# A change to a kernel

A Trainium2 kernel in raw Bass. Each change is traced through the code before it is run; then its result is given, and at the end why.

## The inputs

From the reference program:

~~~python
D_MODEL = 1024
BATCH = 1
SEQ = 512
DEPTH = 1
LRU_WIDTH = 1024
LRU_BLOCKS = 16
LRU_BLOCK_W = LRU_WIDTH // LRU_BLOCKS
CONV_WIDTH = 4
LRU_C = 8.0
HEAD_DIM = 64
N_Q_HEADS = 16
N_KV_HEADS = 4
Q_PER_KV = N_Q_HEADS // N_KV_HEADS
ATTN_WIDTH = N_Q_HEADS * HEAD_DIM
KV_WIDTH = N_KV_HEADS * HEAD_DIM
WINDOW = 128
BLOCK = 128
ROPE_THETA = 10000.0
D_FF = 2816
MACARON_SCALE = 0.5
NORM_EPS = 1e-6
MASK_VALUE = -1e30
IN_WIDTH = 2 * LRU_WIDTH + ATTN_WIDTH + 2 * KV_WIDTH + 2 * D_MODEL
IN_SPLITS = (
    LRU_WIDTH,
    2 * LRU_WIDTH,
    2 * LRU_WIDTH + ATTN_WIDTH,
    2 * LRU_WIDTH + ATTN_WIDTH + KV_WIDTH,
    2 * LRU_WIDTH + ATTN_WIDTH + 2 * KV_WIDTH,
    2 * LRU_WIDTH + ATTN_WIDTH + 2 * KV_WIDTH + D_MODEL,
)
DEPTH_2 = 2
GRID_W = 64
CTX_LEN = 256
N_EVEN = (DEPTH_2 + 1) // 2
N_ODD = DEPTH_2 // 2
EPS = 1e-6
FOURIER_GROUPS = 4
FOURIER_GROUP_DIM = 128
FOURIER_WIDTH = FOURIER_GROUPS * FOURIER_GROUP_DIM
CONV_GROUPS = 4
CONV_WIDTH_2 = 512
CONV_K = 3
def setup_inputs(seed=0):
    out = dict(first_inputs(seed))
    for name, value in second_inputs(seed + 1).items():
        if name != "x":
            out[name + "_2"] = value
    return out
def setup_inputs(seed=0):
    import zlib
    import numpy as np
    out = dict(_drawn_inputs(seed))
    spreads = {}
    factors = {'lru_b_a': 8.0,
     'lru_b_x': 8.0,
     'attn_sinks': 4.373,
     'ffn2_post_g': 2.977,
     'ctx_2': 4.66,
     'b_mod_2': 4.467,
     'norm_mix_g_2': 6.726,
     'norm_ffn_g_2': 35.295,
     'q_norm_g_2': 64.0,
     'k_norm_g_2': 64.0,
     'sink_logit_2': 8.0,
     'b_router_g_2': 64.0,
     'b_router_e_2': 64.0}
    for name, (base, spread) in spreads.items():
        noise = np.random.default_rng([zlib.crc32(name.encode()), seed]).standard_normal(out[name].shape)
        drawn = base * np.exp(spread * noise) if base else spread * noise
        out[name] = __import__('jax').numpy.asarray(drawn.astype(out[name].dtype))
    for name, factor in factors.items():
        out[name] = (out[name] * factor).astype(out[name].dtype)
    return out
~~~

## The kernel

This version passes the check below. Parts that the changes do not touch are left out, as marked.

~~~python
from contextlib import ExitStack
import numpy as np
import concourse.bass as bass
from concourse import mybir
F32 = mybir.dt.float32
F32R = mybir.dt.float32r
I32 = mybir.dt.int32
U32 = mybir.dt.uint32
ACT = mybir.ActivationFunctionType
ALU = mybir.AluOpType
AX = mybir.AxisListType
P = 128
D = 1024
KT = D // P
S = 512
C = 256
SC = S + C
# ... lines 18 to 23 left out
NE = 32
NG = 4
EF = 512
MB = 64
NBMAX = -(-2 * SC // MB) + NE
TABW = NBMAX + 1
# ... lines 30 to 37 left out
XBR, QT, KV, VT, GA, GATE, GL, PL, PA, OUT1 = 0, 8, 16, 18, 20, 28, 36, 44, 52, 60
# ... lines 39 to 61 left out
    rounds, loads, plan, at = 1, 0, {}, {"w": 0, "d": 0}
# ... lines 63 to 72 left out
CONSTS = [("ident", 128), ("ones", 128), ("swap1", 128), ("swap2", 128), ("headsum", 128), ("before", 128),
          ("mask1", 256), ("mask2", 384), ("eps", 1), ("half", 1), ("gdesc", NG), ("edesc", NE), ("head", 4 * P), ("of_head", 32), ("tri_lt", NE), ("tri_le", NE), ("count", max(TABW, MB)), ("spread", MB), ("tok", 2 * TT), ("thr", 16)]
DFT = [("cs_d", 2 * P), ("c_ctx", 2 * C), ("s_ctx", 2 * C), ("c_lat", 4 * S), ("s_lat", 4 * S)]
def offsets(fields):
    at, out = 0, {}
# ... lines 78 to 84 left out
def program(nc, d):
    ctx = ExitStack()
    with ctx:
        def sb(name, shape, dt=F32):
            return ctx.enter_context(nc.sbuf_tensor(name, shape, dt))
        def sem(name):
            return ctx.enter_context(nc.semaphore(name))
# ... lines 92 to 102 left out
        w_low = [sb(f"w_low{s}", [P, SLOT], F32R) for s in range(2)]
        u_split = sb("u_split", [P, KT * SC], F32R)
        u_high = u_split[:, 0:KT * S].rearrange("p (k t) -> p k t", k=KT)
        u_low = sb("u_low", [P, KT, S], F32R)
        w_high = sb("w_high", [P, 2, PIECE], F32R)
        act_high = sb("act_high", [P, FT, S], F32R)
        act_low = sb("act_low", [P, FT, S], F32R)
        sb("big_rest", [P, BIG - 2 * FT * S])
        tabs_split = sb("tabs_split", [P, 4, S], F32R)
        cxt = cxt_s[:, :].rearrange("p (k t) -> p k t", k=KT)
        lat = sb("lat", [P, KT, S])
        vecs = sb("vecs", [P, VEC_N])
        consts = sb("consts", [P, CONST_N])
        mod = sb("mod", [P, 2, 6, KT, 2])
        amod = sb("amod", [P, 2, 2, 2, KT])
        half_g = sb("half_g", [P, 2, KT])
        lam8 = sb("lam8", [P, 8, KT])
        small = sb("small", [P, 96])
        rs = sb("rs", [P, SC])
        tmp = sb("tmp", [P, 4, S])
# ... lines 123 to 184 left out
        ac = part(24 * SC, [TT, 2 * P])
        u2_low = u_split[:, :].rearrange("p (k t) -> p k t", k=KT)
        y_at = 16 * SC - FT * S
        y_low = flat[1][:, y_at:y_at + KT * SC].rearrange("p (k t) -> p k t", k=KT)
        u2_high = y_low
        y_high = flat[0][:, 0:KT * SC].rearrange("p (k t) -> p k t", k=KT)
        ring_at = 24 * SC - FT * S, FT * S - PIECE
        assert TT * 2 * P >= PIECE and 24 * SC + TT * 2 * P + DFT_AT["c_lat"][0] <= FT * S + ring_at[1]
        even_ring = [flat[1][:, a:a + PIECE] for a in ring_at]
        ffn_ring = [w_high[:, h, :] for h in range(2)]
        dft = part(24 * SC + TT * 2 * P, [DFT_AT["c_lat"][0]])
        csd = dft[:, 0:2 * P]
        c_ctx = dft[:, 2 * P:2 * P + 2 * C].rearrange("p (l t) -> p l t", l=2)
        s_ctx = dft[:, 2 * P + 2 * C:2 * P + 4 * C].rearrange("p (l t) -> p l t", l=2)
        c_lat = ar_f[:, 0:4 * S].rearrange("p (l t) -> p l t", l=4)
        s_lat = tmp[:, :, :]
        sq_out = part(m0_at + 2 * D, [KT, S])
        assert att2 <= FT * S and KT * SC <= ring_at[0]
        h_high, h_low = flat[1][:, 0:KT * SC].rearrange("p (k t) -> p k t", k=KT), u2_low
        wslot = [part(2048 * c, [2048]) for c in range(6)]
        wside = [v[:, 0:2048] for v in slot] + [ar_f[:, c * 2048:(c + 1) * 2048] for c in range(2)] + \
            [v[:, :, :].rearrange("p a t -> p (a t)") for v in (tabs, tmp)]
        m0 = 6 * 2048
        xg = part(m0, [D])
        xT = part(m0 + D, [KT, MB])
        hsil = part(m0 + D + EF, [EF])
        hmul = part(m0 + 2 * D, [EF])
        hT = part(m0 + 2 * D + EF, [EF // P, MB])
        ysb = part(m0 + 2 * D + EF + 256, [D])
        scal = part(m0 + 3 * D + 256 + EF, [12, TT])
        third_at = m0 + 3 * D + 256 + EF + 12 * TT
        wthird = [ar_u[:, c * 2048:(c + 1) * 2048] for c in (0, 2, 1)] + [part(third_at + c * 2048, [2048]) for c in range(3)]
        wsets = [wslot, wside, wthird]
        rotated = 10
        assert m0 == m0_at
        yrows = [[part((2 * t + x) * D, [D]) for x in range(2)] for t in range(TT)]
        row_bufs = [xg] + [part(third_at + n * D, [D]) for n in range(2)] + [part(m0 + D, [D])]
        rt = third_at + 2 * D
        lg = part(rt, [TT, ROUTE])
        lgT = part(m0 + D, [SC])
        ge = part(rt + 216, [TT, NG])
        gsel = part(rt + 240, [TT, NG])
        ecand = part(rt + 264, [TT, NE])
        elog = part(rt + 456, [TT, NE])
        oh = [part(rt + 648 + 192 * n, [TT, NE]) for n in range(2)]
        choices = part(rt + 648, [2, TT, NE])
        both = part(rt + 1032, [TT, NE])
        picked = part(rt + 1032, [2, TT, NE])
        rank = part(rt + 1224, [TT, NE])
        over = part(rt + 1416, [TT, NE])
        wr = part(rt + 1608, [KT, ROUTE])
        nbb = part(rt + 1968, [P])
        cmpb = part(rt + 2096, [TABW + 1])
        col = part(rt + 2096 + TABW + 1, [8])
        pos_f = part(rt + 2200, [2, 2, TT])
        place = part(rt + 2200 + 4 * TT, [2, TT])
        at_place = part(m0 + D, [2 * TT, P])
        in_block = part(m0 + D + 2 * TT * P, [2 * TT, TABW])
        used, tab_f = (part(rt + 2200 + 6 * TT + TABW * n, [TABW]) for n in range(2))
# ... lines 244 to 250 stand in the diff
        bank += [ctx.enter_context(nc.psum_tensor(f"bank{i}", [P, 512], F32)) for i in range(4, 8)]
        loaded, vecs_loaded, x_loaded = sem("loaded"), sem("vecs_loaded"), [sem(f"x_loaded{n}") for n in range(4)]
        small_loaded, dft_loaded = sem("small_loaded"), sem("dft_loaded")
        wload = [sem(f"wload{s}") for s in range(2)]
        full = [sem(f"full{j}") for j in range(4)]
        free = [sem(f"free{j}") for j in range(4)]
        phase_done = sem("phase_done")
        mod_load = [sem(f"mod_load{h}") for h in range(2)]
        mod_done, crow_loaded, crow_ready, tabs_loaded = (sem(n) for n in ("mod_done", "crow_loaded", "crow_ready", "tabs_loaded"))
        an_ready, lat_ready, vh_ready, v_ready = (sem(n) for n in ("an_ready", "lat_ready", "vh_ready", "v_ready"))
        sqk_ready, pair_ready, pair_summed = (sem(n) for n in ("sqk_ready", "pair_ready", "pair_summed"))
        sqd_ready, acc_ready = (sem(n) for n in ("sqd_ready", "acc_ready"))
        silu_ready, scaled_ready = sem("silu_ready"), sem("scaled_ready")
        sq_ready, ssum_ready, std_ready, u_ready = (sem(n) for n in ("sq_ready", "ssum_ready", "std_ready", "u_ready"))
        cond_ready, cxt_loaded, csq_ready = sem("cond_ready"), sem("cxt_loaded"), sem("csq_ready")
        wh_ready, wh_used, wl_ready = sem("wh_ready"), sem("wh_used"), sem("wl_ready")
        mh_ready, mu_ready, mx_ready = (sem(n) for n in ("mh_ready", "mu_ready", "mx_ready"))
        un_ready, ah_ready, act_ready = (sem(n) for n in ("un_ready", "ah_ready", "act_ready"))
        xc_ready, roped = sem("xc_ready"), sem("roped")
        lin_full, lin_free = sem("lin_full"), sem("lin_free")
        gx_ready, decay_ready, msq_ready, mult_ready = (sem(n) for n in ("gx_ready", "decay_ready", "msq_ready", "mult_ready"))
        rcol_full, rcol_ready = sem("rcol_full"), sem("rcol_ready")
        gate_ready = sem("gate_ready")
        rope_full, rope_free = sem("rope_full"), sem("rope_free")
        qsq_ready, qsum_full, qstd_ready, qn_ready = (sem(n) for n in ("qsq_ready", "qsum_full", "qstd_ready", "qn_ready"))
        qrec_ready, qspread_full = sem("qrec_ready"), sem("qspread_full")
        s_full, s_evac, max_ready = (sem(n) for n in ("s_full", "s_evac", "max_ready"))
        exp_ready, t_full, t_evac = (sem(n) for n in ("exp_ready", "t_full", "t_evac"))
        rec_ready, rec_full, rec_copied, o_full, o_evac = (sem(n) for n in ("rec_ready", "rec_full", "rec_copied", "o_full", "o_evac"))
        ac_full, ac_ready, dft_full = (sem(n) for n in ("ac_full", "ac_ready", "dft_full"))
        mrg_ready = sem("mrg_ready")
        routing = {n: sem(n) for n in ("lg_full", "lg_copied", "exps_in", "exps", "routed", "route_sums", "expert", "table",
                                       "xt_tr", "xt_cp", "xt_out", "y_last", "got0", "got1", "sum_ready", "sum_tr", "sum_read")}
        moe = [routing | {n: sem(f"{n}_{l}") for n in
                          ("gathered", "xt_full", "xt_ready", "gate_full",
                           "up_full", "sg_ready", "h_ready", "htp_full", "ht_ready", "y_ready", "y_written",
                           "w2_done")} for l in range(2)]
        mload = [[sem(f"mload{g}_{l}") for g in range(3)] for l in range(2)]
# ... lines 289 to 295 stand in the diff
        def loads(l, b, g):
            if b % 3 == 0:
                return mload[l][g], 32 * (b // 3 + 2)
            if b % 3 == 1:
                return sload[l][g], 32 * (b // 3 + 2)
            return tload[g], 32 * ((rotated // 3) * l + b // 3 + 1)
        ROUTED = "onehot", "nblk", "cmp"
        ROUTE_SUMS = "logits", "counts", "ranks", "starts", "exp_row", "tab_full"
        def routed(l, step):
            return (len(ROUTED) + 2 * TT) * l + ROUTED.index(step) + 1
        def placed(l, n):
            return (len(ROUTED) + 2 * TT) * l + len(ROUTED) + n
        def route_sum(l, step):
            return len(ROUTE_SUMS) * l + ROUTE_SUMS.index(step) + 1
        EARLY_ROWS = 4
        class Phase:
            def __init__(self, eng):
                self.eng, self.n = eng, 0
            def end(self):
                self.n += 1
                self.eng.drain().then_inc(phase_done, 1)
                self.eng.wait_ge(phase_done, 4 * self.n)
        UNITS = 4 * KT
        Y_ORDER = [0, 4, 5, 1, 6, 7, 2, 3]
        R_EO, L_EO, W_EO = plan["even_out"][0], plan["even_out"][1], PIECES_BEFORE["even_out"]
        HALVES = [slice(h * PIECE, (h + 1) * PIECE) for h in range(2)]
        def in_ring(p):
            return flat[0][:, FT * S - (4 - p) * PIECE:FT * S - (3 - p) * PIECE] if p in (2, 3) else even_ring[p % 2]
        R_EI, L_EI, W_EI = plan["even_in"][0], plan["even_in"][1], PIECES_BEFORE["even_in"]
        STREAMS = (0, 0, S), (1, S, C)
        def out_ring(p):
            return hx[:, 0:PIECE] if p == 0 else even_ring[p % 2]
        def unit(second, U):
            n, kv, i = U // 8, U // 4 % 2, U % 4
            lo, hi = max(n - 1, 0), (min(n + 1, LT - 1) if second else n) + 1
            return 4 * kv + i, n, kv, lo, hi, (lo - n + 1) * P, hi - lo + (2 if second else 0)
        def turned(second, U, g=0):
            return (UNITS if second else 0) + sum(-(-2 * unit(second, u)[6] // 4) for u in range(U)) + g
        HEAD_TILES = [kt2[:, x, a:b] for x in range(2) for a, b in ((0, S), (S, SC))] + [qt2[:, x, :] for x in range(KT)]
        ROTATED = [0, 2] + list(range(4, 4 + KT))
        NORMS = f[0:8, 4:7, :]
        R_QKV, L_QKV, W_QKV = plan["qkv"][0], plan["qkv"][1], PIECES_BEFORE["qkv"]
        SQ_DONE = 2 * KT
        def width(T):
            return HEAD_TILES[T].shape[1]
        def qkv_ring(p):
            return flat[1][:, KT * SC + p % 4 * PIECE:KT * SC + (p % 4 + 1) * PIECE]
        def ffn_piece(q):
            if q < 4 * GU_ROUNDS:
                j = q % 4
                return j // 2, slice((j % 2) * PIECE, (j % 2 + 1) * PIECE), q % 4
            T, p = divmod(q - 4 * GU_ROUNDS, DOWN_PIECES)
            return T % 2, slice(p * PIECE, min((p + 1) * PIECE, SLOT)), q % 4
        def ring_of(p):
            return p if p < 4 else p % 2
        def piece_at(p):
            return p % 4 // 2, slice((p % 2) * PIECE, (p % 2 + 1) * PIECE)
        R_MIX, W_MIX = plan["mixer"][0], PIECES_BEFORE["mixer"]
        ATT_STEPS = 3 * (UNITS + 3)
        R_WO, L_WO, W_WO = plan["wo"][0], plan["wo"][1], PIECES_BEFORE["wo"]
# ... lines 356 to 366 left out
        def _(sp):
# ... lines 368 to 373 left out
            def stream(name, its, first=0):
                r0, l0, c0 = plan[name]
                with sp.Fori(first, its) as i:
                    for s in range(2):
                        sp.wait_ge(full[2 * s + 1], r0 + i)
                        sp.dma_start(slot[s][:, 0:CHUNK],
                                     d["w"][bass.ds(c0 + 2 * i + s, 1)].rearrange("a p n -> (a p) n")).then_inc(wload[s], 16)
            def stream_down(name):
                r0, l0, c0 = plan[name]
                with sp.Fori(0, 2) as i:
                    for t in range(4):
# ... lines 385 to 389 left out
                        sp.dma_start(slot[s][:, :],
                                     d["wd"][bass.ds(c0 + 4 * i + t, 1)].rearrange("a p n -> (a p) n")).then_inc(wload[s], 16)
            def stream_paired(name, its):
                r0, l0, c0 = plan[name]
                with sp.Fori(0, its) as i:
                    for s in range(2):
# ... lines 396 to 398 left out
                        sp.dma_start(slot[s][:, 0:CHUNK],
                                     d["w"][bass.ds(c0 + 2 * i + s, 1)].rearrange("a p n -> (a p) n")).then_inc(wload[s], 16)
            def stream_experts(l):
# ... lines 402 to 406 left out
                def load(c, e, n=0, wanted=None):
                    dst = wsets[n][c].rearrange("p (k f) -> p k f", k=4 if c < 4 else 2)
                    src = (w1, w3, w2)[c // 2][bass.ds(e + l * NE, 1), c % 2].rearrange("e p k f -> (e p) k f")
                    sp.dma_start(dst, src, cond=wanted).then_inc((mload[l], sload[l], tload)[n][GROUP[c]], 16)
                def block_of(b, done, n=0):
                    e = sp.value_load(exp_i[0:1, bass.ds(b, 1)], min_val=0, max_val=NE - 1)
# ... lines 413 to 438 left out
                last = sp.value_load(exp_i[0:1, TABW:TABW + 1], min_val=15, max_val=NBMAX - 1)
                pairs = sp.value_load(exp_i[0:1, TABW + 1:TABW + 2], min_val=2, max_val=NBMAX // 2 - rotated // 2)
# ... lines 441 to 458 left out
                for b in range(3, rotated):
                    block_of(b, b - 2, b % 3)
                block_of(rotated, rotated - 2, 1)
                block_of(rotated + 1, rotated, 0)
                with sp.Fori(1, pairs) as i:
                    block_of(2 * i + rotated, 2 * i + rotated - 1, 1)
                    block_of(2 * i + rotated + 1, 2 * i + rotated, 0)
                with sp.Fori(2 * pairs + rotated, last + 1) as b:
                    block_of(b, b, 1)
                sp.wait_ge(q["gate_full"], last + 1)
# ... lines 469 to 482 left out
            for t in range(LT):
                sp.wait_ge(moe[1]["sum_read"], TT + t + 1)
                sp.dma_start(d["out"][:, :, t * P:(t + 1) * P], lat[:, :, t * P:(t + 1) * P]).then_inc(stored, 16)
            sp.wait_ge(stored, 16 * LT)
        @block.tensor
        def _(pe):
            phase = Phase(pe)
            norms = [0]
            def split_products(out, piece, low, high, ready, first, last, free_piece=True, low_ready=None):
                n = len(high)
                for k in range(n):
                    if ready:
                        ready(k)
# ... lines 496 to 501 left out
                for k in range(n):
                    mm = nc.tensor.matmul(out, piece[1][k], high[k], start=False, stop=(last and k == n - 1))
# ... lines 504 to 512 left out
            def opening(J, r0, w0, piece):
# ... lines 514 to 518 left out
                for k in range(KT):
                    pe.wait_ge(v_ready, KT * J + k + 1)
                    last = k == KT - 1
                    for j in range(3):
# ... lines 523 to 525 left out
                        if last:
                            mm.then_inc(wh_used, 1)
                        if j < 2:
                            mm = nc.tensor.matmul(bank[j][:, :], wl[k], uh[k], start=False, stop=last)
                            if last:
# ... lines 531 to 539 left out
            def gate_up(n, J):
# ... lines 541 to 552 left out
                with pe.Fori(1, GU_ROUNDS) as i:
                    for j in range(4):
                        tile(j, w0 + j + 1 + i * 4, r0 + i)
            def split_round(name, i, w0, parts, ready, rings=ffn_ring, js=range(4)):
                r0, _, _ = plan[name]
                for j in js:
# ... lines 559 to 562 left out
                    split_products(bank[j][:, :], piece, *parts[j], ready[j], True, True).then_inc(full[j], 1)
            def split_dense(name, its, w0, parts, ready, rings=ffn_ring):
                with pe.Fori(0, its) as i:
                    split_round(name, i, w0, parts, ready, rings)
            def down(n):
                r0, _, _ = plan[f"down{n}"]
                w0 = PIECES_BEFORE[n]
                with pe.Fori(0, 2) as i:
# ... lines 571 to 589 left out
            def both_opening(w0, r0, ring, high, low0):
# ... lines 591 to 593 left out
                for k in range(KT):
                    pe.wait_ge(mu_ready, low0 + k + 1)
                    at, first, last = slice(k * P, (k + 1) * P), k == 0, k == KT - 1
                    for h in range(2):
# ... lines 598 to 600 left out
                        if last:
                            mm.then_inc(wh_used, 1)
                        for st, a, n in STREAMS:
                            mm = nc.tensor.matmul(bank[2 * h + st][:, 0:n], w_low[0][:, HALVES[h]][:, at], high[:, k, a:a + n],
                                                  start=False, stop=last)
                            if last:
# ... lines 607 to 692 left out
            def moe_layer(l):
# ... lines 694 to 705 left out
                def rows(t):
# ... lines 707 to 711 left out
                for t in range(EARLY_ROWS):
                    rows(t)
# ... lines 714 to 718 left out
                nc.tensor.matmul(bank[3][:, 0:nt * NE], const("before"), flat_both, start=True, stop=False)
# ... lines 720 to 727 left out
                for t in range(EARLY_ROWS, nt):
                    rows(t)
# ... lines 730 to 736 left out
                lo, hi = slice(0, MB), slice(MB, 2 * MB)
                def spread_x(b, part, fetched):
                    pe.wait_ge(q["gathered"], 16 * fetched)
                    nc.tensor.matmul(bank[2][:, 0:MB], xg[part, 0:D:KT], ident[part, part], start=True, stop=True)
                    for k in range(1, KT):
                        tr = nc.tensor.transpose(bank[2][:, k * MB:(k + 1) * MB], xg[part, k:D:KT], ident[part, part])
# ... lines 743 to 763 left out
                def out(b, held, first=False):
                    w, landed = held
                    pe.wait_ge(q["ht_ready"], b + 1)
                    if not first:
                        pe.wait_ge(q["y_ready"], b)
# ... lines 769 to 776 left out
                def spread_h(b):
                    pe.wait_ge(q["h_ready"], b + 1)
                    nc.tensor.matmul(bank[6][:, 0:MB], hmul[hi, 0:EF:EF // P], ident[hi, hi], start=True, stop=True)
                    for k in range(1, EF // P):
                        tr = nc.tensor.transpose(bank[6][:, k * MB:(k + 1) * MB], hmul[hi, k:EF:EF // P], ident[hi, hi])
                    tr.then_inc(q["htp_full"], 1)
                pe.wait_ge(q["expert"], l + 1)
                last = pe.value_load(exp_i[0:1, TABW:TABW + 1], min_val=15, max_val=NBMAX - 1)
                pairs = pe.value_load(exp_i[0:1, TABW + 1:TABW + 2], min_val=2, max_val=NBMAX // 2 - rotated // 2)
# ... lines 786 to 791 left out
                for b in range(rotated):
                    block(b, rotating(b), (hi, lo)[b % 2], (b + 1) // 2 + 1, b == 0)
                with pe.Fori(0, pairs) as i:
                    block(2 * i + rotated, in_side(i + 5), hi, i + rotated // 2 + 1)
                    block(2 * i + rotated + 1, in_main(i + 6), lo, i + rotated // 2 + 2)
                with pe.Fori(pairs + rotated // 2, last + 1 - pairs - rotated // 2) as n:
                    block(n + pairs + rotated // 2, in_side(n), lo, n + 2)
# ... lines 799 to 850 left out
            def mixer_tile(t, lo, hi, ready=None):
# ... lines 852 to 855 left out
                for n in range(2 * KT):
# ... lines 857 to 859 left out
                    if ready and n % 2 == 0:
                        ready(n // 2)
# ... lines 862 to 931 left out
            with pe.Fori(1, 4) as i:
# ... lines 933 to 1098 left out
        def _(act):
            phase = Phase(act)
            norms = [0]
            def squares(src, u, a=0, last=True, after=None):
                for k in range(KT):
# ... lines 1104 to 1106 left out
                    if last:
# ... lines 1108 to 1118 left out
            def junction(J, g, high_of, ready, from_x=False):
                for k in range(KT):
# ... lines 1121 to 1124 left out
                    nc.scalar.activation(high_of(k), lat[:, k, :], ACT.Copy, scale=g[:, k:k + 1]).then_inc(ready, 1)
# ... lines 1126 to 1235 left out
                nc.scalar.activation(u_high[:, x:x + 4, at], f[:, x:x + 4, at], ACT.Copy).then_inc(mh_ready, 1)
            def att_rows(second, G):
                N = (UNITS // 4 if second else 0) + G
                act.wait_ge(rec_full, 2 * N + 1)
                nc.scalar.activation(rec_rows, bank[7][0:8, 0:P], ACT.Copy).then_inc(rec_copied, 1)
            def att_spread(second, G):
                N = (UNITS // 4 if second else 0) + G
                act.wait_ge(rec_full, 2 * N + 2)
                if N:
                    act.wait_ge(o_evac, N)
                nc.scalar.activation((rec2 if second else rec1).rearrange("p i q -> p (i q)"), bank[7][:, :], ACT.Copy).then_inc(rec_copied, 1)
            def moe_layer(l):
                q, nt = moe[l], TILES_OF[l]
                act.dma_start(wr, d["wr"][l]).then_inc(small_loaded, 16)
                shifts(l, 1, 8 + 2 * l, nt == TT)
                act.wait_ge(q["lg_full"], l + 1)
                i = nc.scalar.activation(lgT[0:ROUTE, 0:S], bank[2][0:ROUTE, :], ACT.Copy)
                if nt == TT:
                    i = nc.scalar.activation(lgT[0:ROUTE, S:SC], bank[3][0:ROUTE, 0:C], ACT.Copy)
                i.then_inc(q["lg_copied"], 1)
                act.wait_ge(q["exps_in"], 2 * l + 1)
                nc.scalar.activation(ge[:, 0:nt, :], ge[:, 0:nt, :], ACT.Exp).then_inc(q["exps"], 1)
                def rows(t):
                    row = row_bufs[t % len(row_bufs)]
                    act.wait_ge(q["xt_tr"], TT * l + t + 1)
                    if t > 0 and t % len(row_bufs) == 0:
                        act.wait_ge(q["xt_out"], 16 * (TT * l + t))
                    nc.scalar.activation(row[:, 0:512], bank[0][:, :], ACT.Copy)
                    nc.scalar.activation(row[:, 512:D], bank[1][:, :], ACT.Copy).then_inc(q["xt_cp"], 1)
                    act.wait_ge(q["xt_cp"], TT * l + t + 1)
                    act.dma_start(d["rows"][l][t * P:(t + 1) * P, :], row).then_inc(q["xt_out"], 16)
                for t in range(EARLY_ROWS):
                    rows(t)
                act.wait_ge(q["exps_in"], 2 * l + 2)
                nc.scalar.activation(scal[:, 5, 0:nt], scal[:, 4, 0:nt], ACT.Exp).then_inc(q["exps"], 1)
                for t in range(EARLY_ROWS, nt):
                    rows(t)
                def silu(b, first=False):
                    act.wait_ge(q["gate_full"], b + 1)
                    if not first:
                        act.wait_ge(q["h_ready"], b)
                    nc.scalar.activation(hsil[MB:2 * MB, :], bank[0][0:MB, :], ACT.Silu).then_inc(q["sg_ready"], 1)
                def copy_y(b, rows, written=None):
                    act.wait_ge(q["w2_done"], b + 1)
                    if written is not None:
                        act.wait_ge(q["y_written"], 16 * written)
                    nc.scalar.activation(ysb[rows, 0:EF], bank[4][0:MB, :], ACT.Copy)
                    nc.scalar.activation(ysb[rows, EF:D], bank[4][MB:2 * MB, :], ACT.Copy).then_inc(q["y_ready"], 1)
                lo, hi = slice(0, MB), slice(MB, 2 * MB)
                act.wait_ge(q["expert"], l + 1)
                last = act.value_load(exp_i[0:1, TABW:TABW + 1], min_val=15, max_val=NBMAX - 1)
                pairs = act.value_load(exp_i[0:1, TABW + 1:TABW + 2], min_val=2, max_val=NBMAX // 2 - rotated // 2)
                for b in range(rotated):
                    silu(b, b == 0)
                    copy_y(b, (lo, hi)[b % 2], b // 2 if b > 0 and b % 2 == 0 else None)
                with act.Fori(0, pairs) as i:
                    silu(2 * i + rotated)
                    copy_y(2 * i + rotated, lo, i + rotated // 2)
                    silu(2 * i + rotated + 1)
                    copy_y(2 * i + rotated + 1, hi)
# ... lines 1296 to 1302 stand in the diff
                        act.wait_ge(q[f"got{t % 2}"], 32 * ((TT * l + t) // 2))
                    for x in range(2):
                        rows_of = d["yb"][l][x * SC + t * P:x * SC + t * P + P, :]
                        act.dma_start(yrows[t][x], rows_of).then_inc(q[f"got{t % 2}"], 16)
                if l == 0:
                    for p in range(4):
                        qkv_high(p)
                    for t in range(nt):
                        act.wait_ge(q["sum_read"], t + 1)
                        src = lat[:, :, t * P:(t + 1) * P] if t < LT else cxt[:, :, (t - LT) * P:(t - LT + 1) * P]
                        nc.scalar.activation(u2[:, :, t * P:(t + 1) * P], src, ACT.Square).then_inc(sq_ready, 1)
                phase.end()
            halves = [slice(h * PIECE, (h + 1) * PIECE) for h in range(2)]
            def mixer_high(p):
                s, at = piece_at(p)
                used = p - 3 if p < 6 else p - 1
                high(s, at, ring_of(p), 16 * (plan["mixer"][1] + p // 4 + 1), W_MIX + used, hi_ring, lows=True)
            def mixer_first():
                for p in range(2):
                    mixer_high(p)
            act.wait_ge(vecs_loaded, 16)
            ffn(1, 0, "ffn1_pre_g", 0, mixer_first)
            act.wait_ge(mod_done, len(MOD_OF[1]))
            act.dma_start(tabs[:, 0:2, :], d["rope"][:, 0:2, :]).then_inc(tabs_loaded, 16)
            for p in (2, 3):
                mixer_high(p)
            junction(1, vec("mix_pre_g"), lambda k: u_high[:, k, :], vh_ready)
            std()
            ba, bx = vec("lru_b_a"), vec("lru_b_x")
            def raw(x):
                act.wait_ge(full[x % 4], done(QT + x))
                nc.scalar.activation(qk1[:, x, :], bank[x % 4][:, :], ACT.Copy).then_inc(free[x % 4], 1)
            def values(t):
                if t == VT:
                    act.wait_ge(rcol_ready, 1)
                act.wait_ge(full[t % 4], done(t))
                for at in range(2):
                    n = 2 * (t - VT) + at
                    x = nc.scalar.activation(v1[:, n, :], bank[t % 4][:, at * C:(at + 1) * C], ACT.Copy, scale=rs_col[:, n:n + 1])
                x.then_inc(free[t % 4], 1)
            def lru_gates(t):
                act.wait_ge(lin_full, t + 1)
                if t > 3:
                    act.wait_ge(gx_ready, t - 3)
                nc.scalar.activation(gr[:, t, :], bank[4][:, :], ACT.Sigmoid, bias=ba[:, t:t + 1])
                nc.scalar.activation(gi[:, t % 4, :], bank[5][:, :], ACT.Sigmoid, bias=bx[:, t:t + 1]).then_inc(lin_free, 1)
            def decays(first, last):
                for t in range(first, last):
                    nc.scalar.activation(xbr[:, t, 0:S], gr[:, t, :], ACT.Exp, scale=lam8[:, 1, t:t + 1])
                act.drain()
                for t in range(first, last):
                    if t > 3:
                        act.wait_ge(msq_ready, t - 3)
                    nc.scalar.activation(gr[:, t, :], gr[:, t, :], ACT.Tanh, scale=lam8[:, 0, t:t + 1])
                    nc.scalar.activation(tmp[:, t % 4, :], xbr[:, t, 0:S], ACT.Square).then_inc(decay_ready, 1)
            def roots():
                for t in range(KT):
                    act.wait_ge(msq_ready, t + 1)
                    nc.scalar.activation(gr[:, t, :], gr[:, t, :], ACT.Sqrt).then_inc(mult_ready, 1)
            def tanh_half(t, v):
# ... lines 1363 to 1452 left out
            squares(cxt[:, :, :], u2, S, last=False)
# ... lines 1454 to 1466 left out
            def even_chunk(c, i=0, more=True):
                s = c % 2
                for h in range(2):
# ... lines 1470 to 1472 left out
                    for st, a, n in STREAMS:
                        j = 2 * h + st
                        act.wait_ge(full[j], R_EI + 1 + c + i * 2)
                        nc.scalar.activation(pt[:, bass.ds(4 * i + 2 * c + h, 1), a:a + n].rearrange("p a t -> p (a t)"), bank[j][:, 0:n],
# ... lines 1477 to 1479 left out
            with act.Fori(1, 3) as i:
# ... lines 1481 to 1586 left out
        def _(dve):
# ... lines 1588 to 1807 left out
            def moe_layer(l):
# ... lines 1809 to 1867 left out
                nthr = -(-2 * SC // 2 // MB)
# ... lines 1869 to 1881 left out
                nc.vector.tensor_scalar(ovi, ovi, MB.bit_length() - 1, None, ALU.logical_shift_right)
# ... lines 1883 to 1891 left out
                nc.vector.scalar_tensor_tensor(elv, start, float(MB), rkv, ALU.mult, ALU.add)
# ... lines 1893 to 1901 left out
                nc.vector.scalar_tensor_tensor(place[:, :, 0:nt], blk, -float(MB), row, ALU.mult, ALU.add)
# ... lines 1903 to 1906 left out
                for t in range(nt):
                    for x in range(2):
                        nc.vector.tensor_scalar(in_block[:, 2 * t + x, :], const("count")[:, 0:TABW], pos_f[:, 1, x, t:t + 1],
                                                const("tok")[:, x * TT + t:x * TT + t + 1], ALU.is_equal, ALU.mult)
                        nc.vector.tensor_scalar(at_place[:, 2 * t + x, :].rearrange("p (n r) -> p n r", n=2),
                                                const("spread").unsqueeze(1).to_broadcast([P, 2, MB]), place[:, x, t:t + 1], None,
# ... lines 1913 to 1916 left out
                nc.vector.tensor_scalar(exp_i[0:1, TABW + 1:TABW + 2], bank[7][0:1, TABW:TABW + 1], -1.0 - rotated, None, ALU.add)
# ... lines 1918 to 1926 left out
                nc.vector.tensor_tensor(tab_u[0:MB, :], used[0:MB, :], tab_f[0:MB, :], ALU.add)
                nc.vector.tensor_tensor(tab_u[MB:P, 0:TABW - 1], used[MB:P, 1:TABW], tab_f[MB:P, 1:TABW], ALU.add)
                nc.vector.tensor_scalar(out_u[0:MB, :], used[0:MB, :], 0.0, None, ALU.add)
                nc.vector.tensor_scalar(out_u[MB:P, 0:TABW - 1], used[MB:P, 1:TABW], 0.0, None, ALU.add)
# ... lines 1931 to 1934 left out
                def mul(b, first=False):
# ... lines 1936 to 1939 left out
                    nc.vector.tensor_tensor(hmul[MB:2 * MB, :], hsil[MB:2 * MB, :], bank[0][MB:2 * MB, :], ALU.mult).then_inc(q["h_ready"], 1)
                def copy_h(b):
                    dve.wait_ge(q["htp_full"], b + 1)
                    nc.vector.tensor_copy(hT, bank[6][:, 0:EF // P * MB]).then_inc(q["ht_ready"], 1)
                dve.wait_ge(q["expert"], l + 1)
                last = dve.value_load(exp_i[0:1, TABW:TABW + 1], min_val=2, max_val=NBMAX - 1)
# ... lines 1946 to 1952 left out
                with dve.Fori(2, last + 1) as b:
# ... lines 1954 to 2216 left out
            head_normed(9)
            rope(8)
            head_normed(10)
            head_normed(11)
            rope(9)
            rope(10)
            nc.vector.tensor_scalar(minus_sinks, vec("sinks2"), -1.0, None, ALU.mult)
            dve.drain()
            for U in range(UNITS + 10):
                if U > 10 and U % 4 == 3:
                    att_outputs(True, U // 4 - 2)
                if U < UNITS:
                    att_stats(True, U)
                if U == 0:
                    rope(11)
                if UNITS <= U < UNITS + 2:
                    wo_low(2 * (U - UNITS))
                    wo_low(2 * (U - UNITS) + 1)
                if U > 0 and U % 4 == 0 and U <= UNITS:
                    att_recips(True, U // 4 - 1)
                if U > 12 and U % 4 == 1:
                    att2_split(U // 4 - 3)
            for T in range(KT):
                dve.wait_ge(full[T % 4], R_WO + T // 4 + 1)
                nc.vector.scalar_tensor_tensor(lat[:, T, :], bank[T % 4][:, :], mod[:, 1, 2, T, 0:1], lat[:, T, :], ALU.mult,
                                               ALU.add).then_inc(free[T % 4], 1)
                if T % 2 and T < 4:
                    wo_low(T + 3)
                    wo_low(T + 4)
                if 1 < T:
                    dve.wait_ge(sq_ready, SQ_DONE + TT + T)
                    if T > 2:
                        dve.drain()
                    x = nc.vector.tensor_tensor(sq_out[:, 0, :], sq_out[:, 0, :], sq_out[:, T - 1, :], ALU.add)
            x.then_inc(acc_ready, 1)
            mod_norm(1, 1, False)
            moe_layer(1)
        @block.gpsimd
        def _(pool):
            phase = Phase(pool)
            def moe_layer(l):
                q, nt = moe[l], TILES_OF[l]
                pool.wait_ge(q["table"], l + 1)
                pool.wait_ge(q["xt_out"], 16 * (TT * l + nt))
                def gather_rows(rows, places):
                    pool.indirect_dma_start(out=rows, out_offset=None, in_=d["rows"][l],
                                            in_offset=bass.IndirectOffsetOnAxis(ap=places, axis=0),
                                            bounds_check=SC - 1, oob_is_err=False).then_inc(q["gathered"], 16)
                def gather_pair(m):
                    if m > 0:
                        pool.wait_ge(q["xt_full"], 2 * m)
                    gather_rows(xg, tab_u[:, 2 * m:2 * m + 1])
                def gather_next(b):
                    pool.wait_ge(q["xt_full"], b)
                    nc.gpsimd.tensor_copy(idx_u[:, :], tab_u[:, bass.ds(b, 1)])
                    pool.drain()
                    gather_rows(xg, idx_u[:, :])
                def gather(b):
                    pool.wait_ge(q["xt_full"], b)
# ... lines 2276 to 2317 stand in the diff
                pool.wait_ge(wh_ready, count)
                nc.gpsimd.tensor_tensor(w_low[s][:, at], slot[s][:, at], rings[ring][:, 0:at.stop - at.start].bitcast(F32),
                                        ALU.subtract).then_inc(wl_ready, 1)
            def mod_loads(n):
                first = 0 if n == 1 else len(MOD_OF[1])
                for m in range(first, first + len(MOD_OF[n])):
                    if m > 1:
                        pool.wait_ge(mod_done, m - 1)
                    pool.dma_start(mslot[m % 2], d["wm"][(MOD_OF[1] + MOD_OF[2])[m] // 2]).then_inc(mod_load[m % 2], 16)
            halves = [slice(h * PIECE, (h + 1) * PIECE) for h in range(2)]
            pool.wait_ge(x_loaded[3], 16)
            mod_loads(1)
            pool.wait_ge(full[(PA - 1) % 4], done(PA - 1))
            mod_loads(2)
            for h in range(2):
                low(0, halves[h], h, W_EI + 5 + h, even_ring)
            with pool.Fori(1, 3) as i:
                for c in range(2):
                    for h in range(2):
                        low(1 - c, halves[h], h, W_EI + 2 * c + h + 3 + i * 4, even_ring)
            for h in range(2):
                low(1, halves[h], h, W_EI + 15 + h, even_ring)
            phase.end()
            for p in range(KT):
                pool.wait_ge(wh_ready, W_EO + p + 1)
                s, at = p // 2 % 2, HALVES[p % 2]
                nc.gpsimd.tensor_tensor(w_low[s][:, at], slot[s][:, at], out_ring(p).bitcast(F32), ALU.subtract).then_inc(wl_ready, 1)
            moe_layer(0)
            moe_layer(1)
def tiles(w):
    n = w.shape[1] // P
    t = w.reshape(KT, P, n, P).transpose(2, 1, 0, 3).reshape(n // 2, 2, P, KT * P)
    return t.transpose(0, 2, 1, 3).reshape(n // 2, P, CHUNK)
def moving(w):
    return w.reshape(KT, P, C).transpose(1, 0, 2).reshape(1, P, CHUNK)
def columns(v):
    return np.ascontiguousarray(v).reshape(-1, P).T
def fields(named, spec):
    return np.ascontiguousarray(np.concatenate([named[n].reshape(P, w) for n, w in spec], 1))
def rope_table(pos, freqs):
    ang = pos.astype(np.float32)[:, None] * freqs.astype(np.float32)[None, :]
    return np.cos(ang), np.sin(ang)
def constants():
    p = np.arange(P)
    out = {"ident": np.eye(P), "ones": np.ones((P, P)), "headsum": p[:, None] // HD == p[None, :] // HD,
           "swap1": p[:, None] == (p ^ (HD // 2))[None, :], "swap2": p[:, None] == (p ^ (HD // 4))[None, :],
           "before": p[:, None] < p[None, :]}
    i, s1, s2 = p[:, None], np.arange(2 * P)[None, :], np.arange(3 * P)[None, :]
    out["mask1"] = np.where((P + i - s1 >= 0) & (P + i - s1 < P), 0.0, NEG)
    out["mask2"] = np.where(np.abs(s2 - P - i) <= P, 0.0, NEG)
    out["eps"] = np.full((P, 1), EPS)
    out["half"] = p[:, None] // MB
    out["head"] = p[:, None, None] == 2 * np.arange(4)[:, None] + p // HD
    out["of_head"] = 2 * np.arange(4)[:, None] + (p // HD)[:, None, None] == np.arange(8)[None, :]
    out["gdesc"] = np.tile(np.arange(NG, 0, -1), (P, 1))
    out["edesc"] = np.tile(np.arange(NE, 0, -1), (P, 1))
    e = np.arange(NE)
    out["tri_lt"], out["tri_le"] = np.tile(e[:, None] < e, (P // NE, 1)), np.tile(e[:, None] <= e, (P // NE, 1))
    at = np.arange(MB)
    out["spread"] = np.tile(at // 4 + 16 * (at % 4), (P, 1))
    out["count"] = np.tile(np.arange(max(TABW, MB)), (P, 1))
    place = np.arange(2)[:, None] * SC + P * np.arange(TT)
    out["tok"] = 1 + p[:, None] + place.reshape(1, -1)
    out["thr"] = np.tile(MB * np.arange(16), (P, 1))
# ... lines 2382 to 2392 left out
def fourier():
# ... lines 2394 to 2396 left out
    def rows(m):
        return m.reshape(-1, P, m.shape[1]).transpose(1, 0, 2).reshape(P, -1)
    (cd, sd), (cc, sc), (cl, sl) = pair(P), pair(C), pair(S)
    out = {"cs_d": np.concatenate([cd, sd], 1), "c_ctx": rows(cc), "s_ctx": rows(-sc), "c_lat": rows(cl), "s_lat": rows(-sl)}
    return fields({k: v.astype(np.float32) for k, v in out.items()}, DFT)
def kernel(**inputs):
# ... lines 2403 to 2444 left out
    d["rows"] = [nc.dram_tensor(f"rows{l}", (t, D), F32, kind="Internal").ap() for l, t in enumerate((SC, S))]
# ... lines 2446 to 2450 left out
~~~

## The check

Each version is built for the chip and then run in the instruction-level simulator with its race detector on. The run must end, and the outputs must be finite and agree with the reference within bounds. A version can fail by a data race, a semaphore race, a deadlock, NaN or inf, wrong values, a read of memory that it has not written, or a refusal by the build. The simulator fills memory that was never written with NaN and refuses most reads of bytes that still belong to an earlier tile.

## Change 1, to the kernel above

~~~diff
--- before.py
+++ after.py
@@ -244,7 +244,7 @@
         tab_u = sb("tab_u", [P, TABW], U32)
         out_u = sb("out_u", [P, TABW], U32)
         idx_u = sb("idx_u", [P, 1], U32)
-        put_u = sb("put_u", [P, 1], U32)
+        put_u, end_u = sb("put_u", [P, 1], U32), sb("end_u", [MB, 1], U32)
         exp_i = sb("exp_i", [1, TABW + 2], I32)
         two_banks = [ctx.enter_context(nc.psum_tensor(f"bank{2 * i}_{2 * i + 1}", [P, 1024], F32)) for i in range(2)]
         bank = [two_banks[i // 2][:, (i % 2) * 512:(i % 2 + 1) * 512] for i in range(4)]
@@ -289,7 +289,7 @@
         sload = [[sem(f"sload{g}_{l}") for g in range(3)] for l in range(2)]
         tload = [sem(f"tload{g}") for g in range(3)]
         mdone = [[sem(f"mdone{c}_{l}") for c in range(2)] for l in range(2)]
-        stored = sem("stored")
+        stored, last_out = sem("stored"), sem("last_out")
         block = ctx.enter_context(nc.Block())
         TILES_OF = [TT, LT]
         GROUP = (0, 1, 0, 1, 2, 2)
@@ -1296,7 +1296,7 @@
                 with act.Fori(pairs + rotated // 2, last + 1 - pairs - rotated // 2) as n:
                     silu(n + pairs + rotated // 2)
                     copy_y(n + pairs + rotated // 2, lo, n)
-                act.wait_ge(q["y_last"], l + 1)
+                act.wait_ge(q["y_last"], 16 * (l + 1))
                 phase.end()
                 for t in range(nt):
                     if t > 1:
@@ -2276,42 +2276,40 @@
                     nc.gpsimd.tensor_copy(idx_u[0:MB, :], tab_u[0:MB, bass.ds(b, 1)])
                     pool.drain()
                     gather_rows(xg[0:MB, :], idx_u[0:MB, :])
-                def scatter_rows(rows, places):
+                def scatter_rows(rows, places, written="y_written"):
                     pool.indirect_dma_start(out=d["yb"][l], out_offset=bass.IndirectOffsetOnAxis(ap=places, axis=0), in_=rows,
-                                            in_offset=None, bounds_check=2 * SC - 1, oob_is_err=False).then_inc(q["y_written"], 16)
+                                            in_offset=None, bounds_check=2 * SC - 1, oob_is_err=False).then_inc(q[written], 16)
                 def scatter_pair(m):
                     if m > 0:
                         pool.wait_ge(q["y_written"], 16 * m)
                     pool.wait_ge(q["y_ready"], 2 * m + 2)
                     scatter_rows(ysb, out_u[:, 2 * m:2 * m + 1])
-                def scatter_next(b, m):
+                def scatter_next(at, ready, m):
                     pool.wait_ge(q["y_written"], 16 * m)
-                    pool.wait_ge(q["y_ready"], b + 2)
-                    nc.gpsimd.tensor_copy(put_u[:, :], out_u[:, bass.ds(b, 1)])
+                    pool.wait_ge(q["y_ready"], ready)
+                    nc.gpsimd.tensor_copy(put_u[:, :], out_u[:, bass.ds(at, 1)])
                     pool.drain()
                     scatter_rows(ysb, put_u[:, :])
-                def scatter(b, at, m):
-                    pool.wait_ge(q["y_written"], 16 * m)
-                    pool.wait_ge(q["y_ready"], b + 1)
-                    nc.gpsimd.tensor_copy(put_u[0:MB, :], out_u[0:MB, bass.ds(at, 1)])
-                    pool.drain()
-                    scatter_rows(ysb[0:MB, :], put_u[0:MB, :])
                 gather_pair(0)
                 pool.wait_ge(q["expert"], l + 1)
                 last = pool.value_load(exp_i[0:1, TABW:TABW + 1], min_val=15, max_val=NBMAX - 1)
                 pairs = pool.value_load(exp_i[0:1, TABW + 1:TABW + 2], min_val=2, max_val=NBMAX // 2 - rotated // 2)
                 for m in range(1, rotated // 2 + 1):
                     gather_pair(m)
-                    scatter_pair(m - 1)
-                with pool.Fori(0, pairs) as i:
-                    gather_next(2 * i + rotated + 2)
-                    scatter_next(2 * i + rotated, i + rotated // 2)
-                with pool.Fori(pairs + rotated // 2, last + 1 - pairs - rotated // 2) as n:
-                    at = nc.s_assert_within(n + pairs + rotated // 2, 14, NBMAX - 1)
-                    gather(at + 1)
-                    scatter(n + pairs + rotated // 2, at, n)
-                    pool.wait_ge(q["y_written"], 16 * n + 16)
-                pool.drain().then_inc(q["y_last"], 1)
+                    if m < rotated // 2:
+                        scatter_pair(m - 1)
+                with pool.Fori(rotated // 2 - 1, pairs + rotated // 2 - 1) as m:
+                    scatter_next(2 * m, 2 * m + 2, m)
+                    gather_next(2 * m + 4)
+                with pool.Fori(pairs + rotated // 2 - 1, last + 1 - pairs - rotated // 2 - 1) as m:
+                    b = m + pairs + rotated // 2 + 1
+                    gather(nc.s_assert_within(b + 1, 15, NBMAX))
+                    scatter_next(nc.s_assert_within(2 * m, 12, NBMAX - 2), b, m)
+                nc.gpsimd.tensor_copy(end_u[:, :], out_u[0:MB, bass.ds(last, 1)])
+                pool.drain()
+                pool.wait_ge(q["y_ready"], last + 1)
+                pool.sem_inc(last_out, 1)
+                scatter_rows(ysb[0:MB, :], end_u[:, :], "y_last")
                 phase.end()
                 phase.end()
             def low(s, at, ring, count, rings=ffn_ring):
~~~

### Trace

1. The diff, hunk by hunk.
- Hunk 1 adds SBUF tensor `end_u`, [64, 1] uint32.
- Hunk 2 adds semaphore `last_out`.
- Hunk 3: ACT's wait on `y_last` goes from `l + 1` to `16 * (l + 1)`.
- Hunk 4 (GpSimd): `scatter_rows` takes a semaphore name. `scatter_next` takes column, ready count and `m`. `scatter` is removed, with the tail's `wait_ge(y_written, 16 * n + 16)` and `pool.drain().then_inc(y_last, 1)`. The scatters lag by one pair. A final scatter of `ysb[0:64]` through `end_u` signals `y_last` by 16. It touches `ysb`, `xg`, `put_u`, `idx_u`, `out_u`, `yb`, `y_written`, `y_ready`, `gathered`, `xt_full`.

2. Constants. MB = 64, SC = 768, NBMAX = 24 + 32 = 56, TABW = 57, rotated = 10. Write p for `pairs` and L for `last`. The line with `-1.0 - rotated` suggests p = (L − 11) // 2, or (L − 10) // 2 if `last` is already one less than the value it starts from, but the lines that finish it are left out. The other engines' tail runs n from p+5 to L−p−5, block b = n+p+5, so blocks 2p+10 to L. That is L−2p−9 trips. The `out_u` halves pair column b (low) with column b+1 (high), so one scatter of `ysb` at column b writes blocks b and b+1.

3. New GpSimd sequence, p = 2. Static part: gathers 0..5, scatter_pair 0..3, giving `y_written` = 64. First loop m = 4, 5: `scatter_next(8, 10, 4)`, `gather_next(12)`, `scatter_next(10, 12, 5)`, `gather_next(14)`. The old loop gathered 12 and 14 as well. Tail loop: m from 6 to L−p−6, which is L−2p−9 trips under the other engines' bound less one. Checked: range(p+4, L−p−5) has L−2p−9 values, the same count as the other tails. With L = 15: m = 6..7 would be two trips. range(6, 8) confirms it. With L = 16: range(6, 9), three trips.

4. Tail indices, L = 15, p = 2. Trip m = 6: b = 6+2+5+1 = 14, `gather(15)`, `scatter_next(12, 14, 6)`: pair 12/13, correct. Trip m = 7: b = 15, `gather(16)`, `scatter_next(14, 15, 7)`: waits `y_written` ≥ 112 and `y_ready` ≥ 15 (block 14 copied), scatters all 128 rows at column 14. The low half is block 14, correct. The high half uses column 15's places, but `ysb[64:128]` still holds block 13, since ACT's tail is `copy_y(..., lo, n)`. Block 13's rows therefore land at block 15's places in `yb`, to be overwritten by the final scatter of block 15 through `end_u`. For a three-trip tail, m = p+6 has 2m = 2p+12, while the block just copied is b−1 = 2p+11, so the column would be wrong. Whether L−2p can reach 12 depends on the left-out lines. The bounds `last ≥ 15`, `pairs ≥ 2` and the formula (L−11)//2 give L−2p of 11 or 12, and (L−10)//2 would give L−2p of 10 or 11. The printed lines do not settle this.

5. Does ACT overwrite `ysb` under a scatter? `copy_y(n+p+5, lo, n)` waits `y_written` ≥ 16n. Block 14 (n = 7) needs 112, seven scatters: pairs 0..3, 8/9, 10/11, 12/13. The seventh is trip m = 6, which waits only on `y_ready` ≥ 14 and `xt_full` ≥ 15. Block 15 (n = 8) needs 128, trip m = 7. The high copies without a wait follow a low copy that waited on the previous pair's scatter. Closed by `act.wait_ge(q["y_written"], 16 * written)`.

6. Deadlock? Trip m = 6 first runs `gather(15)`, waiting `xt_full` ≥ 15, that is the spread of block 14, which sits in block 13's step on PE and needs gather 14, already issued. Trip m = 7 waits `xt_full` ≥ 16: block 15's spread in PE's block 14, needing gather 15 and at most `y_ready` ≥ 14. The old tail gathered at+1 before scattering at, with the same `xt_full` values. The body of `block` is left out. In the first loop, `scatter_next(8, 10, 4)` needs block 9's copy, and PE's block 9 needs `gathered` ≥ 16·6, met by the six static gathers. `scatter_next(10, 12, 5)` needs block 11, whose step on PE holds block 12's spread and so needs 7 gathers, the seventh being `gather_next(12)`, issued before. No cycle is found.

7. Final scatter against the last tail scatter, on `yb`. Both write block 15's places (step 4). The final one waits `y_ready` ≥ L+1 = 16. ACT raises that only after `copy_y(15)`, which waited `y_written` ≥ 128, the completion of trip m = 7. The Trainium skill, "DMA: Bandwidth & Descriptors", says the full increment means the data has landed, and each scatter waits for the previous one, so 128 is unambiguous. The order is closed through ACT.

8. A one-trip tail (L = 2p+10). Trip m = p+4 scatters pair 2p+8/2p+9 only. The final scatter writes block L. Correct.

9. Semaphore `y_last`. It lives in `routing`, shared by both layers: 16 after layer 0, 32 after layer 1, matching `16 * (l + 1)`. ACT waits on it before `phase.end()` and before reading `yb`. Earlier scatters are complete by step 7. Only GpSimd-queue DMAs now increment it. Whether another engine waits on `y_last` in left-out lines cannot be seen.

10. Semaphore `last_out`. `pool.sem_inc(last_out, 1)` is waited on by no printed line, so no wait can be met wrongly. It separates the `y_ready` wait from the DMA and carries no data order.

11. `end_u`, `put_u`, `idx_u`. `end_u` is written by `tensor_copy` from `out_u[0:64, last]`, column ≤ 55 of 57, then drained before the scatter. In layer 1 the rewrite follows two `phase.end()` barriers that ACT joined after `y_last` = 16. `put_u` is rewritten after `y_written` ≥ 16m, all earlier scatters done. `idx_u` is rewritten after `xt_full`, which follows the previous gather's `gathered` wait on PE. Columns 2m ≤ 54 read `out_u[64:128]` within the written 0..55. The asserts hold: 2m = 2p+8 ≥ 12, b+1 ≥ 15.

12. Gather against `xg`. `gather_next(2m+4)` waits `xt_full` ≥ 2m+4, as before; only its position moved later. `gathered` totals are unchanged: 6 + p + tail trips.

13. Weighing. For tails of one or two trips, counts, columns and orders agree. The riskiest new access is the full-height scatter in the last tail trip, which puts stale rows on block L's places; `pool.wait_ge(q["y_ready"], last + 1)` with ACT's `y_written` wait orders the correcting scatter after it. The open risk is a three-trip tail giving wrong values, which the printed lines do not show. The version is expected to pass.

Verdict before the run: it passes the check (chance of passing: 62 in 100).

### Result

The version passed the check. It also gave the right result on a Trainium2 chip.

## Why change 1 passed

A near version failed with a data race:

~~~text
RaceCondition: Single-core race (core 0)
WRITE(put_u) without proper synchronization with prior op READ(put_u) that updates y_written_0 to 256, but this WRITE only waited on y_written_0 >= 240.
Prior Instruction I-15845 :  PL DMACopy out=[dt.float32@yb0_set:[[1024, 1536], [1, 1024]]] in=[dt.float32@big_set+15104:[[22560, 128], [1, 1024]], dt.uint32@put_u_set:[[1, 128], [1, 1]], R[Pool_val_1535_15843]] queue=qPoolDynamic mode=Copy oob_is_err=False cce_op=AluOpType.bypass single_packet=False ant_dge_precooked=False  update:S[y_written_0]+=16
Current Instruction I-15854 :  PL TensorCopy out=[dt.uint32@put_u_set:[[1, 64], [1, 1]]] in=[dt.uint32@out_u_set:R[Pool_tmp_15857][[57, 64], [1, 1]]] 
~~~

From that version to this one:

~~~diff
--- before.py
+++ after.py
@@ -245,5 +245,5 @@
         out_u = sb("out_u", [P, TABW], U32)
         idx_u = sb("idx_u", [P, 1], U32)
-        put_u = sb("put_u", [P, 1], U32)
+        put_u, end_u = sb("put_u", [P, 1], U32), sb("end_u", [MB, 1], U32)
         exp_i = sb("exp_i", [1, TABW + 2], I32)
         two_banks = [ctx.enter_context(nc.psum_tensor(f"bank{2 * i}_{2 * i + 1}", [P, 1024], F32)) for i in range(2)]
@@ -2306,9 +2306,9 @@
                     gather(nc.s_assert_within(b + 1, 15, NBMAX))
                     scatter_next(nc.s_assert_within(2 * m, 12, NBMAX - 2), b, m)
-                nc.gpsimd.tensor_copy(put_u[0:MB, :], out_u[0:MB, bass.ds(last, 1)])
+                nc.gpsimd.tensor_copy(end_u[:, :], out_u[0:MB, bass.ds(last, 1)])
                 pool.drain()
                 pool.wait_ge(q["y_ready"], last + 1)
                 pool.sem_inc(last_out, 1)
-                scatter_rows(ysb[0:MB, :], put_u[0:MB, :], "y_last")
+                scatter_rows(ysb[0:MB, :], end_u[:, :], "y_last")
                 phase.end()
                 phase.end()
~~~

The fragile place is the index copy after GpSimd's tail loop. The last `scatter_next` waits `y_written` ≥ 16m, copies into `put_u` and issues a scatter that reads it. The copy of column `last` follows with no wait on that scatter's completion. The Trainium skill, "DMA: Bandwidth & Descriptors", gives the rule for the wait: of the values of a DMA's semaphore, only the full completion increment means that all its data has landed.

The near version copied into `put_u[0:MB, :]`. Its message names the pair: scatter I-15845 reads 128 entries of `put_u` and raises `y_written_0` to 256; copy I-15854 writes 64 partitions having waited for 240. That is m = 15: 16·15 = 240, one scatter short. In `scatter_next` the same kind of rewrite is protected by `pool.wait_ge(q["y_written"], 16 * m)`.

The passing version writes `end_u[:, :]`, whose one reader is the final scatter. Layer 1 rewrites it after `phase.end()`, which ACT joins after `act.wait_ge(q["y_last"], 16 * (l + 1))`.

The second risk is `yb`: in a two-trip tail the full-height scatter puts stale high rows on block `last`'s places. `pool.wait_ge(q["y_ready"], last + 1)` orders the correcting scatter, since ACT's `copy_y` first waits on `y_written` for that scatter. Whether the near version's race corrupts data on a chip: not run.

The trace in hindsight. Steps 11 and 7 decided it: `end_u` has no reader in flight, and the final scatter follows the last tail scatter through ACT. Step 11 did not ask why `put_u` could not serve, the place the near version broke; step 13 ranked `yb` riskiest.

Step 5 is false in "waits only on `y_ready` ≥ 14 and `xt_full` ≥ 15": trip m = 6 also waits `y_written` ≥ 96, met by the six earlier scatters. Step 12's "only its position moved later" holds for the place in the loop body, not for the order of issue: both versions issue gather 12 between the scatters of pairs 8/9 and 10/11, and what moved is the scatter of pair 12/13, now behind `gather(15)`, and that of block 14, now behind `gather(16)`.

Step 2's p = (L − 11) // 2 was a guess on left-out lines; step 6 rested on the left-out body of `block`. The result settles deadlock and the wrong column of a three-trip tail for these inputs; other routings are not run.

To carry over. When a change adds an index copy for an indirect DMA after a loop of such DMAs, check that the copy either comes behind the full completion of the last DMA reading that index tile (by its own wait, through another engine's wait as `idx_u` does, or by an explicit GpSimd drain ahead of it) or writes a tile of its own.
